# A change to a kernel

A Trainium2 kernel in Tile. Each change is traced through the code before it is run; then its result is given, and at the end why.

## The inputs

From the reference program:

~~~python
D_MODEL = 1024
BATCH = 1
SEQ = 512
DEPTH = 1
SSM_HEADS = 16
SSM_HEAD_DIM = 64
SSM_WIDTH = SSM_HEADS * SSM_HEAD_DIM
SSM_GROUPS = 2
SSM_STATE = 128
CONV_WIDTH = 4
CHUNK = 128
CONV_DIM = SSM_WIDTH + 2 * SSM_GROUPS * SSM_STATE
ATT_HEADS = 16
ATT_HEAD_DIM = 64
ATT_WIDTH = ATT_HEADS * ATT_HEAD_DIM
Q_BLOCK = 128
MIX_WIDTH = SSM_WIDTH + ATT_WIDTH
D_FF = 4 * D_MODEL
SPLITS = [SSM_WIDTH,
          SSM_WIDTH + CONV_DIM,
          SSM_WIDTH + CONV_DIM + SSM_HEADS,
          SSM_WIDTH + CONV_DIM + SSM_HEADS + ATT_WIDTH,
          SSM_WIDTH + CONV_DIM + SSM_HEADS + 2 * ATT_WIDTH,
          SSM_WIDTH + CONV_DIM + SSM_HEADS + 3 * ATT_WIDTH]
IN_COLS = SPLITS[-1] + ATT_HEADS
DEEPNORM_ALPHA = (2.0 * DEPTH) ** 0.25
DEEPNORM_BETA = (8.0 * DEPTH) ** -0.25
LN_EPS = 1e-5
RMS_EPS = 1e-5
HEAD_DIM = 64
N_Q_HEADS = 8
N_KV_HEADS = 2
Q_REP = N_Q_HEADS // N_KV_HEADS
ATTN_WIDTH = N_Q_HEADS * HEAD_DIM
KV_WIDTH = N_KV_HEADS * HEAD_DIM
WINDOW = 128
def setup_inputs(seed=0):
    out = dict(first_inputs(seed))
    for name, value in second_inputs(seed + 1).items():
        if name != "x":
            out[name + "_2"] = value
    return out
def setup_inputs(seed=0):
    import zlib
    import numpy as np
    out = dict(_drawn_inputs(seed))
    spreads = {}
    factors = {'conv_b': 6.241,
     'ln1_b': 2.981,
     'ln2_b': 3.117,
     'b_in_2': 3.012,
     'sinks_2': 50.595,
     'ln_v_g_2': 5.92,
     'ln_v_b_2': 25.869,
     'b_spatial_2': 4.199,
     'b_router_2': 3.664,
     'b_gate_2': 8.0,
     'b_up_2': 8.0,
     'b_down_2': 6.376,
     'ln2_b_2': 2.851,
     'b_out_2': 2.905}
    for name, (base, spread) in spreads.items():
        noise = np.random.default_rng([zlib.crc32(name.encode()), seed]).standard_normal(out[name].shape)
        drawn = base * np.exp(spread * noise) if base else spread * noise
        out[name] = __import__('jax').numpy.asarray(drawn.astype(out[name].dtype))
    for name, factor in factors.items():
        out[name] = (out[name] * factor).astype(out[name].dtype)
    return out
~~~

## The kernel

This version passes the check below. Parts that the changes do not touch are left out, as marked.

~~~python
import math
from contextlib import ExitStack
import numpy as np
import concourse.bass as bass
import concourse.tile as tile
from concourse import mybir
from concourse.masks import make_identity
from concourse._compat import with_exitstack
F32 = mybir.dt.float32
F32R = mybir.dt.float32r
BF16 = mybir.dt.bfloat16
I32 = mybir.dt.int32
U32 = mybir.dt.uint32
AF = mybir.ActivationFunctionType
OP = mybir.AluOpType
AX = mybir.AxisListType
PSUM = bass.MemoryType.PSUM
DRAM = bass.MemoryType.DRAM
P = 128
T = 512
D = 1024
# ... lines 22 to 25 left out
E = 32
# ... lines 27 to 39 left out
def tile_kernel(ctx, tc, I, out, dbg=None):
    nc = tc.nc
    dve, act, pool, pe, sp = nc.vector, nc.scalar, nc.gpsimd, nc.tensor, nc.sync
    def dump(name, ap, idx=None):
        if dbg and name in dbg:
            d = dbg[name] if idx is None else dbg[name][idx]
            sp.dma_start(d, ap)
    const = ctx.enter_context(tc.tile_pool(name="const", bufs=1))
    dram = ctx.enter_context(tc.tile_pool(name="dram", bufs=1, space=DRAM))
    early = ExitStack()
    wring = early.enter_context(tc.tile_pool(name="wring", bufs=1))
    keep = early.enter_context(tc.tile_pool(name="keep", bufs=1))
    cols = const.tile([P, NCOL], F32, name="cols")
    sp.dma_start(cols, I["cols"])
    def col(name, j=0, parts=P):
        o, w = COLS[name]
        return cols[:parts, o + j:o + j + 1]
    ident = const.tile([P, P], F32, name="ident")
    make_identity(nc, ident)
    ones = const.tile([P, P], F32, name="ones")
    dve.memset(ones, 1.0)
    epsc = const.tile([P, 1], F32, name="epsc")
    dve.memset(epsc, EPS)
    iota_e = const.tile([P, E], F32, name="iota_e")
# ... lines 64 to 69 stand in the diff
    pool.memset(strict, 1.0)
    pool.affine_select(strict, strict, pattern=[[1, P]], compare_op=OP.is_gt, fill=0.0, base=0,
                       channel_multiplier=-1)
    onesb = const.tile([P, P], BF16, name="onesb")
    pool.memset(onesb, 1.0)
    mod = const.tile([P, 48], F32, name="mod")
    modp = const.tile([P, 48], F32, name="modp")
    fcol = const.tile([P, 16], F32, name="fcol")
    ysr = [keep.tile([P, T + 4], F32, name=f"ys{j}") for j in range(8)]
    ys = [t[:, 4:] for t in ysr]
    def load_w(src, shape=(8, P)):
        w = wring.tile([P, *shape], F32, name="wraw", tag="wraw", bufs=3)
        sp.dma_start(w, src)
        return w
    def split_w(w, shape=(8, P)):
        h = wring.tile([P, *shape], F32R, name="wh", tag="wh", bufs=2)
        l = wring.tile([P, *shape], F32R, name="wl", tag="wl", bufs=2)
        act.copy(h, w)
# ... lines 88 to 90 left out
        pe.matmul(ps, wh, xh, start=first, stop=False)
        pe.matmul(ps, wh, xl, start=False, stop=False)
        pe.matmul(ps, wl, xh, start=False, stop=last)
# ... lines 94 to 108 left out
    def mix(a_, b_, nb):
        live = [a_, b_]
        while live:
            for g, n in ((a_, 1), (b_, nb)):
# ... lines 113 to 120 left out
    def proj(src, ps, xh, xl, rate=0, gen=None, at=()):
        wh, wl = split_w(load_w(src))
        n = len(xh)
        for k in range(n):
            mm3(ps, wh[:, k], wl[:, k], xh[k], xl[k], k == 0, k == n - 1)
            pump(rate)
            if k in at:
# ... lines 128 to 131 left out
    def row_bcast(ps, cl):
        for c in range(4):
            pe.transpose(ps[:, c * P:(c + 1) * P], cl[:, c:c + 1].to_broadcast([P, P]), ident)
    def rms_rstd(pool_, bankf, acc, dst):
        ps = bankf("prms")
        col_sums(ps, 0, acc)
        c4 = pool_.tile([P, 4], F32, name="rmsc", tag="rmsc", bufs=2)
        act.activation(c4, ps[:, :4], AF.Sqrt, bias=epsc, scale=1.0 / D)
        dve.reciprocal(c4, c4)
        yield
        ps = bankf("prms")
        row_bcast(ps, c4)
        act.copy(dst, ps)
    class Norm:
# ... lines 146 to 150 left out
        def add(self, j, r):
# ... lines 152 to 164 left out
        def finish(self):
            ps = self.bank("pns")
            col_sums(ps, 0, self.S)
            col_sums(ps, 4, self.Q)
            c = self.pool.tile([P, 12], F32, name="nc")
            dve.tensor_scalar(c[:, :8], ps[:, :8], 1.0 / D, None, op0=OP.mult)
            dve.tensor_mul(c[:, 8:], c[:, :4], c[:, :4])
            dve.tensor_sub(c[:, 4:8], c[:, 4:8], c[:, 8:])
            act.activation(c[:, 4:8], c[:, 4:8], AF.Sqrt, bias=epsc)
            dve.reciprocal(c[:, 4:8], c[:, 4:8])
            dve.scalar_tensor_tensor(c[:, 8:], c[:, :4], -1.0, c[:, 4:8], op0=OP.mult, op1=OP.mult)
            self.r, self.m = self.bank("pnr"), self.bank("pnm")
            row_bcast(self.r, c[:, 4:8])
            row_bcast(self.m, c[:, 8:])
# ... lines 179 to 187 left out
    def bank(name, parts=P):
        return pp.tile([P, T], F32, name=name, tag="bank")
# ... lines 190 to 204 left out
    with tc.tile_pool(name="pa0", bufs=1) as pa:
# ... lines 206 to 219 left out
    pool.affine_select(upper, upper, pattern=[[1, P]], compare_op=OP.is_ge, fill=0.0, base=0, channel_multiplier=-1)
    cmask = bcp.tile([P, P], F32, name="cmask")
    dve.memset(cmask, 0.0)
    pool.affine_select(cmask, cmask, pattern=[[1, P]], compare_op=OP.is_ge, fill=NEG, base=0, channel_multiplier=-1)
# ... lines 224 to 246 left out
        ps = bank("pz")
# ... lines 248 to 251 left out
    pf = pf_ctx.enter_context(tc.tile_pool(name="pf", bufs=1, reuse_waits="tile"))
    ND = 34
    def dt_chain(pd):
        def small(name, w=128):
# ... lines 256 to 266 left out
        act.activation(e_, e_, AF.Exp, scale=-1.0)
# ... lines 268 to 307 left out
        rows = pf.tile([32, T], F32, name="rows", tag="u_t")
# ... lines 309 to 312 left out
    def conv(j, raw, last=False):
# ... lines 314 to 317 left out
        for w in range(1, 4):
            dst = raw[:, 4:] if w == 3 else t
# ... lines 320 to 339 left out
        ps = bank("pbc")
# ... lines 341 to 345 left out
    def fox_s(j, b):
# ... lines 347 to 355 left out
        for qb in range(4):
# ... lines 357 to 362 left out
            mx = pf.tile([P, 4], F32, name="mx", tag="mx", bufs=8)
# ... lines 364 to 366 left out
            dve.tensor_tensor_reduce(out=pr[:, qb * P:], in0=ps[:, qb * P:nk], in1=cumd[:, qb], scale=1.0,
                                     scalar=mx[:, 0:1] if qb else NEG, op0=OP.subtract, op1=OP.max,
                                     accum_out=mx[:, 1:2])
# ... lines 370 to 397 left out
        for kb in range(1, 4):
# ... lines 399 to 460 left out
    px = px_ctx.enter_context(tc.tile_pool(name="px", bufs=1, reuse_waits="tile"))
# ... lines 462 to 466 left out
    def ssm_prep():
# ... lines 468 to 490 left out
        for c in range(4):
            xes = []
            for hf in range(2):
# ... lines 494 to 500 left out
                if c < 3:
                    xe = px.tile([P, 512], F32, name="xe", tag="csb", bufs=4)
# ... lines 503 to 563 left out
    pr2 = ctx.enter_context(tc.tile_pool(name="pr2", bufs=1, side="right", reuse_waits="tile"))
    def big(name, i):
        return pr2.tile([P, D], F32, name=name, tag=f"big{i}")
# ... lines 567 to 579 left out
        ps = bank("pb_")
# ... lines 581 to 588 left out
    with tc.tile_pool(name="p2", bufs=1, reuse_waits="tile") as p2:
# ... lines 590 to 621 left out
    with tc.tile_pool(name="pfi", bufs=1, reuse_waits="tile") as pfi:
# ... lines 623 to 646 left out
    with tc.tile_pool(name="pfo", bufs=1, reuse_waits="tile") as pfo:
        def ff_k(k):
            fh = pfo.tile([P, T], F32R, name="fh", tag="fh", bufs=5)
            fl = pfo.tile([P, T], F32R, name="fl", tag="fl", bufs=5)
# ... lines 651 to 658 left out
        for g in range(2):
            pso = [bank("pfo") for _ in range(4)]
            held = []
            for kk in range(16):
                wh, wl = split_w(load_w(I["w_fo"][g, kk], shape=(2, 512)), shape=(2, 512))
                for k2 in range(2):
                    k = 2 * kk + k2
                    held.append((k, wh[:, k2], wl[:, k2], *ff_k(k)))
                    if k < 28:
                        held_k, wh_, wl_, fh, fl = held.pop()
# ... lines 669 to 680 left out
    sb = pm_ctx.enter_context(tc.tile_pool(name="p4", bufs=1, reuse_waits="tile"))
    pin_ctx = ExitStack()
    pin = pin_ctx.enter_context(tc.tile_pool(name="pin", bufs=1, reuse_waits="tile"))
    m2 = sb.tile([P, 2, 2 * P], F32, name="m2")
    dve.memset(m2, 0.0)
    pool.affine_select(m2[:, :, :P], m2[:, :, :P], pattern=[[0, 2], [1, P]], compare_op=OP.is_gt, fill=NEG, base=0,
                       channel_multiplier=-1)
    pool.affine_select(m2[:, :, P:], m2[:, :, P:], pattern=[[0, 2], [-1, P]], compare_op=OP.is_ge, fill=NEG, base=0,
                       channel_multiplier=1)
# ... lines 690 to 697 left out
        ln12.append(pr2.tile([P, D], F32, name="ln12", tag="wada", bufs=2))
        sp.dma_start(ln12[i][:, None, :], I["ln12"][i:i + 1].partition_broadcast(P))
    iota_pt = pr2.tile([P, 1], F32, name="iota_pt")
    dve.tensor_scalar(iota_pt, iota_p, float(T), None, op0=OP.add)
# ... lines 702 to 706 left out
    selr = pr2.tile([P, E], F32R, name="selr")
# ... lines 708 to 712 left out
    bgu = const.tile([P, D], F32R, name="bgu", tag="csil")
# ... lines 714 to 724 left out
    pool.affine_select(wsp, wsp, pattern=[[0, 8], [1, P]], compare_op=OP.is_ge, fill=0.0, base=0,
                       channel_multiplier=-1)
# ... lines 727 to 759 left out
        for hf in range(2):
# ... lines 761 to 768 left out
        ps = bank("pvt2")
# ... lines 770 to 773 left out
    def att_s(j, b, n0, box):
        kv, h = j // 2, 2 * j + b
        r = slice(b * 64, b * 64 + 64)
        ps = bank("ps2")
        pr = pin.tile([P, 2, 2 * P], F32, name="pr2", tag="pr2", bufs=3)
# ... lines 779 to 789 left out
        for i in range(2):
            sl = slice(max(i * 2 * P, o0), (i + 1) * 2 * P)
# ... lines 792 to 802 left out
    def att_v(j, b, n0, box, yp):
# ... lines 804 to 809 left out
        pt = pin.tile([P, 4, P], F32, name="pt2", tag="pt2", bufs=2)
        act.copy(pt[:, o0 // P:], pst[:, o0:].rearrange("p (c n) -> p c n", n=P))
        yield
        for i in range(2):
            n = n0 + i
            for kk in range(2 if n else 1):
                kb = n - kk
                pe.matmul(yp[r, n * P:(n + 1) * P], vt2[:, kb, kv * 64:kv * 64 + 64],
                          pt[:, 2 * i + 1 - kk], start=kk == 0, stop=kk == 1 or n == 0)
        yield
    def att_all():
        items = [(j, b, n0) for j in range(4) for b in range(2) for n0 in (0, 2)]
        box, yps = [], {}
        for i in range(len(items) + 2):
            if i < len(items):
                att_s(*items[i], box)
                yield
            if i >= 2:
# ... lines 828 to 830 left out
                yield from att_v(j, b, n0, box, yps[j])
                if b == 1 and n0 == 2:
                    act.copy(mix_h(j), yps[j])
                    dve.tensor_sub(mixL[j], yps[j], mixH[j].bitcast(F32))
                    dump("att2", mixH[j].bitcast(F32), j)
    def gate_j(j):
        ps = bank("pgt")
        for c in range(4):
            pe.transpose(ps[:, c * P:(c + 1) * P], gel[j][:, c * P:(c + 1) * P], ident)
# ... lines 840 to 843 left out
        dve.tensor_reduce(gs[:, 0], ps8, axis=AX.X, op=OP.add)
        dve.tensor_scalar(gs[:, 0], gs[:, 0], 1.0 / 64, None, op0=OP.mult)
        dve.tensor_sub(gx, ps8, gs[:, 0].unsqueeze(2).to_broadcast([P, 8, 64]))
        act.square(gq, gx)
        yield
        dve.tensor_reduce(gs[:, 1], gq, axis=AX.X, op=OP.add)
        act.activation(gs[:, 1], gs[:, 1], AF.Sqrt, bias=epsc, scale=1.0 / 64)
        dve.reciprocal(gs[:, 1], gs[:, 1])
        yield
        dve.tensor_mul(gx, gx, gs[:, 1].unsqueeze(2).to_broadcast([P, 8, 64]))
        gx4 = gx.rearrange("p (c a) d -> p c (a d)", c=4)
        dve.tensor_mul(gx4, gx4, lnv[:, 0:1, j * P:(j + 1) * P].to_broadcast([P, 4, P]))
        dve.tensor_add(gx4, gx4, lnv[:, 1:2, j * P:(j + 1) * P].to_broadcast([P, 4, P]))
        yield
        yield
        ps = bank("psg")
# ... lines 860 to 866 left out
        dve.tensor_add(o.rearrange("p (c n) -> p c n", c=4), ps.rearrange("p (c n) -> p c n", c=4),
                       bsp[:, j:j + 1].to_broadcast([P, 4, P]))
# ... lines 869 to 871 left out
    for i in range(8):
        ps = bank("pj2")
        proj(I["w_in2"][i], ps, x2H, x2L, 1)
        if i < 2:
            act.activation(qt2[2 + i], ps, AF.Identity, bias=bq[:, 2 + i:3 + i], scale=0.125)
        elif i < 4:
            act.activation(gel[i], ps, AF.Gelu_apprx_tanh, bias=col("b_in2", 10 + i))
        else:
            act.activation(ug[i - 4], ps, AF.Gelu_apprx_tanh, bias=col("b_in2", 2 + i))
    drain()
    for j in range(4):
        dve.tensor_mul(sg_[j], sg_[j], ug[j])
        dump("sgu", sg_[j], j)
        act.copy(mix_h(4 + j), sg_[j])
        dve.tensor_sub(mixL[4 + j], sg_[j], mixH[4 + j].bitcast(F32))
    pin_ctx.close()
    pm_ctx.close()
    NR1, NR = 11, 14
# ... lines 890 to 896 stand in the diff
                yield name, e, kk
        for i in range(E + 1):
            if i < E:
                yield from mat("w_gate", i)
                yield from mat("w_up", i)
            if i > 0:
                yield from mat("w_down", i - 1)
    regs = {}
    raw_it = raw_order()
    ring = list(range(NR))
    def raw_tile():
        ring.append(ring.pop(0))
        return (er1 if ring[-1] < NR1 else sb).tile([P, 2, D], F32, name="eraw", tag=f"eraw{ring[-1]}")
    def raw_dma(raw, name, e, kk, late=False):
        last = e == E - 1
        if e >= PRE:
            if e not in regs:
                regs[e] = sp.value_load(permi[0:1, e:e + 1], min_val=0, max_val=E - 1)
            e = regs[e]
        src = I[name][bass.ds(e, 1), kk * 256:(kk + 1) * 256, :]
        src = src.rearrange("a (k p) f -> p (a k) f", p=P)
        if late:
            tc.keep_in_program_order(pool.dma_start(raw, src))
        else:
            halves = 2 if (name, kk) == ("w_down", 3) and last else 1
            for q in range(halves):
                ks = slice(2 * q // halves, 2 * (q + 1) // halves)
                sp.dma_start(raw[:, ks], src[:, ks])
    def top_up(n, late=False):
        while len(raws) < n:
            item = next(raw_it, None)
            if item is None:
                return
            raw = raw_tile()
            raw_dma(raw, *item, late)
            raws.append(raw)
    hd = dram.tile([T, D], F32, name="hd")
    accd = dram.tile([T + P, D], F32, name="accd")
    pso = [[bank("po2") for hf in range(2)] for c in range(4)]
    def out2_res(c):
        for hf in range(2):
            for k in range(4):
                pe.matmul(pso[c][hf][:, k * P:(k + 1) * P], x2[4 * hf + k][:, c * P:(c + 1) * P], ident,
                          start=False, stop=False, skip_group_check=True)
    def out2(k, c, w):
        tk = slice(c * P, (c + 1) * P)
        for hf in range(2):
            s_ = slice(hf * 512, (hf + 1) * 512)
            for i, (a_, b_) in enumerate(((mixH, w[0]), (mixL, w[0]), (mixH, w[1]))):
                pe.matmul(pso[c][hf], a_[k][:, tk], b_[:, s_], start=k == 0 and i == 0, stop=k == 7 and i == 2,
                          skip_group_check=True)
    wo = {}
    for k in range(8):
        wo[k] = split_w(load_w(I["w_o2r"][k], shape=(D,)), shape=(D,))
# ... lines 951 to 958 left out
    def out2_end(c):
        for k in (6, 7):
            out2(k, c, wo[k])
    NV = 6
    top = sm.tile([P, 4, 8], F32, name="top")
    tix = sm.tile([P, 4, 8], U32, name="tix")
    tif = sm.tile([P, 4, 4], F32, name="tif")
    lg = sm.tile([P, 4, E], F32, name="lg")
# ... lines 967 to 974 stand in the diff
    def ln3_stats(c):
        bs = sm.tile([P, 2, 6], F32, name="bs", tag="bs", bufs=2)
        mv = mvs[c]
        for hf in range(2):
            dve.bn_stats(bs[:, hf], pso[c][hf])
        dve.bn_aggr(mv[:, :2], bs)
        act.activation(mv[:, 1:2], mv[:, 1:2], AF.Sqrt, bias=epsc)
        dve.reciprocal(mv[:, 1:2], mv[:, 1:2])
        dve.scalar_tensor_tensor(mv[:, 2:3], mv[:, 0:1], -1.0, mv[:, 1:2], op0=OP.mult, op1=OP.mult)
    def ln3(c):
        mv = mvs[c]
        ht[c] = big("ht", c)
        for hf in range(2):
            s_ = slice(hf * 512, (hf + 1) * 512)
            h_ = ht[c][:, s_]
            if c < 2:
                act.activation(h_, pso[c][hf], AF.Identity, bias=mv[:, 2:3], scale=mv[:, 1:2])
                dve.tensor_mul(h_, h_, ln12[0][:, s_])
                pool.tensor_add(h_, h_, ln12[1][:, s_])
            else:
                dve.scalar_tensor_tensor(h_, pso[c][hf], mv[:, 0:1], ln12[0][:, s_], op0=OP.subtract, op1=OP.mult)
                dve.scalar_tensor_tensor(h_, h_, mv[:, 1:2], ln12[1][:, s_], op0=OP.mult, op1=OP.add)
        sp.dma_start(hd[c * P:(c + 1) * P, :], ht[c])
        dump("h2", ht[c], c)
    def route(c):
        hTc = sm.tile([P, 8, P], F32, name="hTc", tag="up" if c % 2 else "gt")
        for q in range(2):
            ps = bank("pht")
            for k in range(4):
                kk = 4 * q + k
                pe.transpose(ps[:, k * P:(k + 1) * P], ht[c][:, kk * P:(kk + 1) * P], ident)
            act.copy(hTc[:, 4 * q:4 * q + 4], ps.rearrange("p (k n) -> p k n", k=4))
        ps = bank("plg")
# ... lines 1008 to 1013 left out
        dve.tensor_tensor(oh[:, 4 * c:4 * c + 4], iota_e[:, None, :].to_broadcast([P, 4, E]),
                          tif[:, c].unsqueeze(2).to_broadcast([P, 4, E]), op=OP.is_equal)
        dve.tensor_reduce(sel[:, c], oh[:, 4 * c:4 * c + 4].rearrange("p k e -> p e k"), axis=AX.X, op=OP.add)
# ... lines 1017 to 1027 left out
    sb = ctx.enter_context(tc.tile_pool(name="t2", bufs=1, reuse_waits="tile"))
# ... lines 1029 to 1036 left out
    ps = bank("ppos")
    for c in range(4):
        for i in range(c + 1):
            pe.matmul(ps[:, c * E:(c + 1) * E], strict if i == c else onesb, selb[:, i], start=i == 0, stop=i == c)
    for i in range(4):
        pe.matmul(ps[:, 4 * E:5 * E], onesb, selb[:, i], start=i == 0, stop=i == 3)
    dve.scalar_tensor_tensor(posm, ps[:, :4 * E].rearrange("p (c e) -> p c e", c=4), 1.0, sel, op0=OP.add, op1=OP.mult)
    dve.tensor_copy(cnt, ps[:, 4 * E:5 * E])
    pps.close()
    pg = ctx.enter_context(tc.tile_pool(name="t2ps", bufs=1, space=PSUM, reuse_waits="tile"))
# ... lines 1047 to 1053 stand in the diff
        dve.tensor_add(t[:, 0], pv[:, :, 0], pv[:, :, 1])
# ... lines 1055 to 1083 stand in the diff
            src_ = src[:, :, lo:hi] if q == 0 else d_
# ... lines 1085 to 1115 stand in the diff
        l = sb.tile([P, D], F32R, name="el", tag="el", bufs=4)
        act.copy(h, raw_k)
        (pool if ns[0] < 4 else dve).tensor_sub(l, raw_k, h.bitcast(F32))
        ns[0] += 1
        return h, l
    want, cap, lent = [0], [NR], []
    def ring_slot(i, shape, dtype=F32):
        return (er1 if i < NR1 else sb).tile(shape, dtype, name="lent", tag=f"eraw{i}")
    def ring_tile(shape, dtype=F32):
# ... lines 1125 to 1129 left out
    def ring_k(k):
        if k % 2 == 0:
            box["raw"] = raws.pop(0)
        yield box["raw"][:, k % 2]
        if k % 2:
            if want[0]:
                want[0] -= 1
                cap[0] -= 1
                lent.append(ring.pop(0))
            top_up(cap[0])
    def loop_k(name, er):
        box["raw"] = []
        def load():
            raw = ring_tile([P, 2, D])
            kk = box["n"]
            box["n"] += 1
            src = I[name][bass.ds(er, 1), kk * 256:(kk + 1) * 256, :]
            sp.dma_start(raw, src.rearrange("a (k p) f -> p (a k) f", p=P))
            box["raw"].append(raw)
        def get(k):
            if k == 0:
                box["n"] = 0
            if k % 2 == 0:
                load()
            yield box["raw"][-1][:, k % 2]
        return get
    def expert_mm(xs, pss, bias=None, sel_=None, mid=None, get=ring_k):
        if bias is not None:
            r = slice(64 * bias, 64 * bias + 64)
            for ps in pss:
                for hf in range(2):
                    pe.matmul(ps[:, hf], sel_[r].to_broadcast([64, P]), bgu[r, hf * 512:(hf + 1) * 512],
                              start=True, stop=False)
        for k in range(8):
            for go in (mid or {}).get(k, ()):
                go()
            for raw in get(k):
                h, l = split_k(raw)
            for (xh, xl), ps in zip(xs, pss):
                for hf in range(2):
                    s_ = slice(hf * 512, (hf + 1) * 512)
# ... lines 1171 to 1179 stand in the diff
        h, l = [operand(tag + n) for n in "HL"] if isinstance(tag, str) else tag
        n = 8 // cuts
        for q in range(cuts):
            ks = slice(q * n, (q + 1) * n)
            for k in range(q * n, (q + 1) * n):
                pe.transpose(ps[:, k], src[:, k * P:(k + 1) * P], ident)
# ... lines 1186 to 1197 stand in the diff
    def epi_gate(pG, g=None):
        g = sm.tile([P, D], F32, name="gt", tag="gt") if g is None else g
        dve.tensor_scalar(g, pG.rearrange("p a b -> p (a b)"), 7.0, None, op0=OP.min)
        act.activation(g, g, AF.Silu, scale=1.702)
        return g
    def epi_up(pU, g, u_=None):
        u_ = sm.tile([P, D], F32, name="up", tag="up") if u_ is None else u_
# ... lines 1205 to 1211 stand in the diff
            ny[0] += 1
# ... lines 1213 to 1228 stand in the diff
            dve.tensor_copy(pb[:, :d_], pa[:, :d_])
            dve.tensor_add(pb[:, d_:], pa[:, d_:], pa[:, :NB - d_])
            pa = pb
# ... lines 1232 to 1244 stand in the diff
            mt = sm.tile([P, NQ, NB], F32, name="mt", tag="gt")
            dve.tensor_tensor(mt, it16[:, q0:q0 + NQ].unsqueeze(2).to_broadcast([P, NQ, NB]),
                              rk[:, None, :].to_broadcast([P, NQ, NB]), op=OP.is_equal)
            for q in range(2):
                m_ = sm.tile([P, NQ, NB], F32, name="mt2", tag="up")
                dve.tensor_mul(m_, mt, codes[:, q:q + 1].to_broadcast([P, NQ, NB]))
                dve.tensor_reduce(tbl[:, q, q0:q0 + NQ], m_, axis=AX.X, op=OP.add)
        tbi = sb.tile([P, 2, NI], I32, name="tbi")
# ... lines 1253 to 1262 stand in the diff
        me = sb.tile([P, E], F32, name="me")
# ... lines 1264 to 1270 stand in the diff
        tw = sb.tile([P, 4, NV], BF16, name="tw")
        dve.tensor_copy(tw[:, :, 0:3], tv[:, :, 0, 0:3])
        gd = sb.tile([P, 4], F32, name="gd")
        dve.tensor_copy(gd, pe4[:, 1])
        for q in range(3):
            dve.tensor_copy(tw[:, :, 3 + q], gd)
            if q < 2:
                dve.tensor_sub(gd, gd, tw[:, :, 3 + q])
        oh = onehot(pe4[:, 0])
        ps = pg.tile([P, NV], F32, name="pidx2", tag="pt", bufs=1)
        for c in range(4):
            pe.matmul(ps, oh[:, c], tw[:, c], start=c == 0, stop=c == 3)
        slot_tok(ps[:, None, 0:3], 1, ig, is_)
        slot_gate(ps[:, None, 3:6], 1, gc)
        dve.tensor_scalar(se, rowe, eb[:, 0:1], None, op0=OP.is_equal)
# ... lines 1286 to 1288 left out
    def block(er, cl):
        prepare(cl, ixB[:, 0:1], ixB[:, 1:2], gcB, seB)
        xg = sm.tile([P, D], F32, name="xgB", tag="gt")
        xgather(ixB[:, 0:1], xg)
        x = transposed(xg, "A")
        pG = psum2("G")
        expert_mm([x], [pG], 0, seB, get=loop_k("w_gate", er))
        gs_ = epi_gate(pG)
        pU = psum2("U")
        expert_mm([x], [pU], 1, seB, get=loop_k("w_up", er))
        hid = epi_up(pU, gs_)
        h = transposed(hid, "B", 1.0 / 1.702)
        pD = psum2("D")
        expert_mm([h], [pD], get=loop_k("w_down", er))
        finish(pD, gcB, ixB[:, 1:2], sm.tile([P, D], F32, name="yB", tag="gt"))
    box = {}
    psg_ = pg.tile([P, 2, 2, 3], F32, name="pidx", tag="pt", bufs=1)
    ohs = [onehot(posm[:, :, e]) for e in range(2)]
# ... lines 1307 to 1309 left out
    slot_tok(psg_[:, 0], 2, idxg[:, 0:2], idxs[:, 0:2])
    xg_ = xg_of(0)
    box["xg"] = xg_of(1)
    for c in range(5):
        tc.keep_in_program_order(pool.dma_start(accd[c * P:(c + 1) * P, :], ht[c % 4]))
# ... lines 1315 to 1317 left out
    dve.tensor_sub(gx_, top[:, :, :4], top[:, :, 0:1].to_broadcast([P, 4, 4]))
    act.activation(gx_, gx_, AF.Exp)
    dve.tensor_reduce(gsum, gx_, axis=AX.X, op=OP.add)
    dve.tensor_scalar(gsum, gsum, ALPHA, None, op0=OP.mult)
    dve.reciprocal(gsum, gsum)
    dve.tensor_mul(gx_, gx_, gsum.unsqueeze(2).to_broadcast([P, 4, 4]))
    ohg = sm.tile([P, 16, E], F32, name="ohg", tag="gt")
    dve.tensor_mul(ohg, oh, gx_.rearrange("p c k -> p (c k)").unsqueeze(2).to_broadcast([P, 16, E]))
    dve.tensor_reduce(gates, ohg.rearrange("p (c k) e -> p c e k", c=4), axis=AX.X, op=OP.add)
    split_gates(0, PRE, gates)
    psg_ = pg.tile([P, 2, 3], F32, name="pidx", tag="D", bufs=1)
    for e in range(2):
        for c in range(4):
            pe.matmul(psg_[:, e], ohs[e][:, c], tv[:, c, e, 3:6], start=c == 0, stop=c == 3)
    slot_gate(psg_, 2, gsl[:, 0:2])
    box["x"] = transposed(xg_, "A", cuts=4)
# ... lines 1334 to 1346 stand in the diff
        box["W"] = ring_slot(lent[1], [P, 2, D])
        xgather(idxg[:, E:], box["W"][:, 0])
    def two_x():
        box["x2"] = transposed(box["W"][:, 0], (box["C"][:, 0], box["C"][:, 1]))
    def two_h():
        box["h2"] = transposed(box["W"][:, 1], (box["C"][:, 0], box["C"][:, 1]), 1.0 / 1.702)
        give_back(lent[1])
    gT = sb.tile([3 * E, T], F32R, name="gT")
    u_ = None
    for e in range(E):
        x, two = [box["x"]], e == PS
        pG = [psum2("G")]
        if two:
            x.append(box["x2"])
            pG.append(psum2("U"))
        if e == PS - 4:
            at = sb.tile([P, 4], F32, name="at2")
            dve.tensor_scalar(at, posP[:, :, PS], float(P), None, op0=OP.subtract)
            idx_group(PS, 1, at, E)
            want[0] = 2
        if e == PS - 2:
# ... lines 1368 to 1381 stand in the diff
            tbl, tbi, niv = table()
        elif e == 24 + 1:
            ps = pg.tile([P, 512], F32, name="pgT", tag="pt", bufs=1)
            g3 = sm.tile([P, 4, 3, E], F32, name="g3", tag="gt")
            dve.tensor_copy(g3, gates.unsqueeze(2).to_broadcast([P, 4, 3, E]))
            for c in range(4):
                pe.transpose(ps[:3 * E, c * P:(c + 1) * P], g3[:, c].rearrange("p a e -> p (a e)"), ident)
            act.copy(gT, ps[:3 * E])
            r = slice(2 * E, 3 * E)
            dve.tensor_sub(gT[r], ps[r], gT[r].bitcast(F32))
        if e == E - 3:
            want[0] = 3
        elif e == E - 2:
            b0, bdn, lnr = (ring_slot(lent.pop(), sh, d_) for sh, d_ in
                            (([3 * E, D], F32), ([3 * E, D], F32R), ([P, 2, D], F32)))
            for q in range(3):
                sp.dma_start(b0[q * E:(q + 1) * E], I["b_down"])
            act.copy(bdn, b0)
            r = slice(E, 2 * E)
# ... lines 1401 to 1412 stand in the diff
            h, pD = [box["h"]], [psum2("D")]
# ... lines 1414 to 1424 stand in the diff
        u_ = nu
    pD = psum2("D")
    expert_mm([box["h"]], [pD])
    gcol = gsl[:, E - 1:E]
    tokf = sb.tile([P, 1], F32, name="tokf")
    dve.tensor_copy(tokf, idxs[:, E - 1:E])
    iot = sm.tile([P, T], F32, name="iot", tag="gt")
    pool.iota(iot, pattern=[[1, T]], base=0, channel_multiplier=0, allow_small_or_imprecise_dtypes=True)
    S = ring_tile([P, T], F32R)
    dve.tensor_scalar(S, iot, tokf, None, op0=OP.is_equal)
    rs = [ring_tile([P, D]) for c in range(4)]
    yh, yl = [ring_tile([P, 2, 512], F32R) for i in range(2)]
    for hf in range(2):
        act.mul(yh[:, hf], pD[:, hf], gcol)
        dve.scalar_tensor_tensor(yl[:, hf], pD[:, hf], gcol, yh[:, hf].bitcast(F32), op0=OP.mult, op1=OP.subtract)
    epsa = sb.tile([P, 1], F32, name="epsa")
    dve.memset(epsa, EPS / ALPHA ** 2)
    def last_norm():
        for c in range(4):
            sp.dma_start(rs[c], accd[c * P:(c + 1) * P, :])
        for c in range(4):
            tk = slice(c * P, (c + 1) * P)
            ps = psum2(("G", "U", "pt", "D")[c])
            for hf in range(2):
                s_ = slice(hf * 512, (hf + 1) * 512)
                pe.matmul(ps[:, hf], gT[:, tk], bdn[:, s_], start=True, stop=False)
                pe.matmul(ps[:, hf], ident, rs[c][:, s_], start=False, stop=False)
                pe.matmul(ps[:, hf], S[:, tk], yh[:, hf], start=False, stop=False)
                pe.matmul(ps[:, hf], S[:, tk], yl[:, hf], start=False, stop=True)
            bs = sm.tile([P, 2, 6], F32, name="bs", tag="bs", bufs=2)
            mv = mvs[c]
            for hf in range(2):
                dve.bn_stats(bs[:, hf], ps[:, hf])
            dve.bn_aggr(mv[:, :2], bs)
            act.activation(mv[:, 1:2], mv[:, 1:2], AF.Sqrt, bias=epsa)
            dve.reciprocal(mv[:, 1:2], mv[:, 1:2])
            dve.scalar_tensor_tensor(mv[:, 2:3], mv[:, 0:1], -1.0, mv[:, 1:2], op0=OP.mult, op1=OP.mult)
            for hf in range(2):
                s_ = slice(hf * 512, (hf + 1) * 512)
                r = rs[c][:, s_]
                act.activation(r, ps[:, hf], AF.Identity, bias=mv[:, 2:3], scale=mv[:, 1:2])
# ... lines 1466 to 1472 left out
    n_items = nc.values_load(niv[0:1, 0:1], min_val=0, max_val=NI)
    ring[:] = ring[:NR - 10]
    with tc.For_i(0, n_items, 1) as it:
        er = sp.value_load(tbi[0:1, 0, bass.ds(it, 1)], min_val=0, max_val=E - 1)
        block(er, bass.ds(it, 1))
        is_last = nc.values_load(tbi[0:1, 1, bass.ds(it, 1)], min_val=0, max_val=1)
        with tc.For_i(0, is_last, 1) as it2:
            last_norm()
def host(inputs):
    A = {k: np.asarray(v) for k, v in inputs.items()}
    c = np.ascontiguousarray
    r = {}
    x = A["x"][0]
    r["xT"] = c(x.T.reshape(8, P, T).transpose(1, 0, 2))
    r["c"] = c(A["c"])
    r["w_ada"] = c(A["w_ada"][0].T.reshape(48, P, D))
    w_in = A["w_in"][0]
    def blocks(w, kc=8):
        return c(w.reshape(kc, P, -1, P).transpose(2, 1, 0, 3))
# ... lines 1492 to 1558 left out
~~~

## The check

Each version is built for the chip and then run in the instruction-level simulator with its race detector on. The run must end, and the outputs must be finite and agree with the reference within bounds. A version can fail by a data race, a semaphore race, a deadlock, NaN or inf, wrong values, a read of memory that it has not written, or a refusal by the build. The simulator fills memory that was never written with NaN and refuses most reads of bytes that still belong to an earlier tile. Tile gives a tile its slot at its first write; tiles of one tag take their slots in the order in which the code first writes them, while other ready work may be reordered; a deadlock over slots is found when the kernel is built.

## Change 1, to the kernel above

~~~diff
--- before.py
+++ after.py
@@ -64,6 +64,8 @@
     pool.iota(iota_e, pattern=[[1, E]], base=0, channel_multiplier=0, allow_small_or_imprecise_dtypes=True)
     iota_r = const.tile([P, P], BF16, name="iota_r")
     pool.iota(iota_r, pattern=[[1, P]], base=1, channel_multiplier=0, allow_small_or_imprecise_dtypes=True)
+    iota_r2 = const.tile([P, P], BF16, name="iota_r2")
+    pool.iota(iota_r2, pattern=[[0, 2], [1, 64]], base=1, channel_multiplier=0, allow_small_or_imprecise_dtypes=True)
     iota_p = const.tile([P, 1], F32, name="iota_p")
     pool.iota(iota_p, pattern=[[0, 1]], base=0, channel_multiplier=1, allow_small_or_imprecise_dtypes=True)
     strict = const.tile([P, P], BF16, name="strict")
@@ -890,7 +892,8 @@
     er1 = ctx.enter_context(tc.tile_pool(name="er1", bufs=1, side="right", reuse_waits="tile"))
     sm = ctx.enter_context(tc.tile_pool(name="t2s", bufs=1, side="right", reuse_waits="tile"))
     raws = []
-    PRE, PS = 4, 18
+    PRE, PS, NL = 4, 17, 14
+    small = [e >= PRE and e % 2 == 0 for e in range(E)]
     def raw_order():
         def mat(name, e):
             for kk in range(4):
@@ -967,8 +970,8 @@
     oh = sm.tile([P, 16, E], BF16, name="oh")
     sel = sm.tile([P, 4, E], F32, name="sel")
     selb = sm.tile([P, 4, E], BF16, name="selb")
-    posm = sm.tile([P, 4, E], F32, name="posm")
-    gates = sm.tile([P, 4, E], F32, name="gates")
+    posg = sm.tile([P, 4, 2, E], F32, name="posg")
+    posm, gates = posg[:, :, 0], posg[:, :, 1]
     cnt = sm.tile([P, E], F32, name="cnt")
     ht = [None] * 4
     mvs = [sm.tile([P, 3], F32, name=f"mv{c}") for c in range(4)]
@@ -1047,7 +1050,9 @@
     idxg = sb.tile([P, E + 1], I32, name="idxg")
     idxs = sb.tile([P, E + 1], I32, name="idxs")
     gsl = sb.tile([P, E + 1], F32, name="gsl")
-    def slot_tok(ps, n, ig, is_):
+    hfc = sb.tile([P, 1], F32, name="hfc")
+    dve.tensor_scalar(hfc, iota_p, 64.0, None, op0=OP.is_ge)
+    def slot_tok(ps, n, ig, is_, halves=()):
         pv = sb.tile([P, n, 3], F32, name="pvi", tag=f"pvi{n}", bufs=2)
         t = sb.tile([P, 3, n], F32, name="tmpi", tag=f"tmpi{n}", bufs=2)
         dve.tensor_copy(pv, ps)
@@ -1055,29 +1060,48 @@
         dve.tensor_copy(ig, t[:, 0])
         dve.tensor_scalar(t[:, 2], pv[:, :, 2], -1.0, 1.0, op0=OP.mult, op1=OP.add)
         dve.scalar_tensor_tensor(is_, t[:, 2], iota_pt, t[:, 0], op0=OP.mult, op1=OP.add)
+        for i in halves:
+            dve.scalar_tensor_tensor(t[:, 1, i:i + 1], t[:, 2, i:i + 1], iota_pt, t[:, 0, i:i + 1], op0=OP.mult,
+                                     op1=OP.add)
+            dve.scalar_tensor_tensor(is_[:, i:i + 1], t[:, 1, i:i + 1], 2.0, hfc, op0=OP.mult, op1=OP.add)
     def slot_gate(ps, n, gc):
         pv = sb.tile([P, n, 3], F32, name="pvg", tag=f"pvg{n}", bufs=2)
         dve.tensor_copy(pv, ps)
         dve.tensor_add(gc, pv[:, :, 0], pv[:, :, 1])
         dve.tensor_add(gc, gc, pv[:, :, 2])
-    def onehot(at):
+    def onehot(at, rows=None):
         oh = sb.tile([P, 4, P], BF16, name="ohr", tag="ohr", bufs=2)
         for c in range(4):
-            dve.tensor_scalar(oh[:, c], iota_r, at[:, c:c + 1], None, op0=OP.is_equal)
+            dve.tensor_scalar(oh[:, c], iota_r if rows is None else rows, at[:, c:c + 1], None, op0=OP.is_equal)
         return oh
     def idx_group(g0, n, at=None, to=None):
         ps = pg.tile([P, n, NV], F32, name="pidx", tag="pt", bufs=1)
         for e in range(g0, g0 + n):
-            oh = onehot((posm if e < PRE else posP)[:, :, e] if at is None else at)
+            oh = onehot((posm if e < PRE else posP)[:, :, e] if at is None else at, iota_r2 if small[e] else None)
             for c in range(4):
                 pe.matmul(ps[:, e - g0], oh[:, c], tv[:, c, e], start=c == 0, stop=c == 3)
         sl = slice(g0, g0 + n) if to is None else slice(to, to + 1)
-        slot_tok(ps[:, :, 0:3], n, idxg[:, sl], idxs[:, sl])
+        slot_tok(ps[:, :, 0:3], n, idxg[:, sl], idxs[:, sl], [i for i in range(n) if small[g0 + i]])
         slot_gate(ps[:, :, 3:6], n, gsl[:, sl])
-    posP = sb.tile([P, 4, E], F32, name="posP")
+    posP = sb.tile([P, 4, E], F32, name="posP", tag="posP")
     selP = sb.tile([P, E], F32R, name="selP")
     permi = sb.tile([P, E], I32, name="permi")
-    mx = sb.tile([P, E], F32, name="mx")
+    permf = sb.tile([P, 2, E], F32, name="permf")
+    rks = sb.tile([P, E], F32, name="rks")
+    rowe = sb.tile([P, 1], F32, name="rowe")
+    for q in range(4):
+        pool.iota(rowe[q * E:(q + 1) * E], pattern=[[0, 1]], base=0, channel_multiplier=1,
+                  allow_small_or_imprecise_dtypes=True)
+    pool.iota(rks[:, :PRE], pattern=[[1, PRE]], base=0, channel_multiplier=0, allow_small_or_imprecise_dtypes=True)
+    rk2 = rks[:, PRE:].rearrange("p (i j) -> p i j", j=2)
+    nb = (PS - PRE + 1) // 2
+    for o_, n_, j_, base, step in ((0, nb, 1, PRE + nb - 1, -1), (nb, NL - nb, 1, PRE + nb, 1), (0, NL, 0, PRE + NL, 1)):
+        pool.iota(rk2[:, o_:o_ + n_, j_], pattern=[[step, n_]], base=base, channel_multiplier=0,
+                  allow_small_or_imprecise_dtypes=True)
+    caps = sb.tile([P, E], F32, name="caps")
+    pool.memset(caps, float(P))
+    pool.memset(caps[:, PRE:].rearrange("p (i j) -> p i j", j=2)[:, :, 0], 64.0)
+    pool.memset(caps[:, PS:PS + 1], 2.0 * P)
     def split_gates(lo, hi, src):
         d_ = sm.tile([P, 4, E], F32, name="gd3", tag="up")[:, :, lo:hi]
         for q in range(3):
@@ -1085,31 +1109,36 @@
             dve.tensor_copy(tv[:, :, lo:hi, 3 + q], src_)
             if q < 2:
                 dve.tensor_sub(d_, src_, tv[:, :, lo:hi, 3 + q])
-    def exchange():
-        w = sm.tile([P, 16, E], F32, name="xw", tag="gt")
-        perm, keep, xe, t, gatP = w[:, 0], w[:, 1], w[:, 2], w[:, 4:8], w[:, 8:12]
-        dve.tensor_scalar(perm, cnt, float(P), -1024.0, op0=OP.is_gt, op1=OP.mult)
-        dve.tensor_add(perm, perm, iota_e)
-        dve.tensor_reduce(xe[:, 0:1], perm[:, PRE:], axis=AX.X, op=OP.min)
-        dve.tensor_scalar(xe[:, 1:2], xe[:, 0:1], 0.0, None, op0=OP.is_lt)
-        dve.scalar_tensor_tensor(xe[:, 0:1], xe[:, 0:1], 1024.0 - PS, xe[:, 1:2], op0=OP.add, op1=OP.mult)
-        dve.tensor_scalar(xe[:, 0:1], xe[:, 0:1], float(PS), None, op0=OP.add)
-        dve.tensor_scalar(mx, iota_e, xe[:, 0:1], None, op0=OP.is_equal)
-        dve.tensor_scalar(keep, mx, -1.0, 1.0, op0=OP.mult, op1=OP.add)
-        dve.tensor_mul(perm, iota_e, keep)
-        dve.scalar_tensor_tensor(perm, mx, float(PS), perm, op0=OP.mult, op1=OP.add)
-        dve.tensor_copy(perm[:, PS:PS + 1], xe[:, 0:1])
-        dve.tensor_copy(permi, perm)
-        dve.tensor_scalar(selP, perm, rowe, None, op0=OP.is_equal)
-        mb, kb = (m_[:, None, :].to_broadcast([P, 4, E]) for m_ in (mx, keep))
-        for src, dst in ((posm, posP), (gates, gatP)):
-            dve.tensor_mul(t, src, mb)
-            dve.tensor_reduce(xe[:, 4:8], t, axis=AX.X, op=OP.add)
-            dve.tensor_mul(t, src[:, :, PS:PS + 1].to_broadcast([P, 4, E]), mb)
-            dve.tensor_mul(dst, src, kb)
-            dve.tensor_add(dst, dst, t)
-            dve.tensor_copy(dst[:, :, PS], xe[:, 4:8])
-        split_gates(PRE, E, gatP)
+    def ranks():
+        w = sm.tile([P, 4, E], F32, name="xw", tag="gt")
+        key, t, kc = w[:, 0], w[:, 1], w[:, 2]
+        dve.scalar_tensor_tensor(key, cnt, 64.0, iota_e, op0=OP.mult, op1=OP.subtract)
+        dve.tensor_scalar(key[:, :PRE], iota_e[:, :PRE], -1.0, 1e6, op0=OP.mult, op1=OP.add)
+        for i, src in enumerate((key, cnt)):
+            dve.scalar_tensor_tensor(t, src, 1.0, selr.bitcast(F32), op0=OP.mult, op1=OP.mult, accum_out=kc[:, i:i + 1])
+        dve.tensor_copy(cntc, kc[:, 1:2])
+        dve.tensor_scalar(t, key, kc[:, 0:1], None, op0=OP.is_gt)
+        dve.tensor_reduce(kc[:, 2:3], t, axis=AX.X, op=OP.add)
+        dve.tensor_scalar(selP, rks, kc[:, 2:3], None, op0=OP.is_equal)
+        ps = pg.tile([2 * E, T], F32, name="ppgT", tag="pt", bufs=1)
+        box["posgT"] = posgT = sm.tile([2 * E, T], F32, name="posgT", tag="up")
+        for c in range(4):
+            pe.transpose(ps[:, c * P:(c + 1) * P], posg[:, c].rearrange("p a e -> p (a e)"), ident)
+        act.copy(posgT, ps)
+    def places():
+        sf, posgT = selP.bitcast(F32), box["posgT"]
+        ps = pg.tile([P, 5, 2, E], F32, name="pposP", tag="pt", bufs=1)
+        for i, src in enumerate((rowe, cntc)):
+            pe.matmul(ps[:, 4, i], src[:E].to_broadcast([E, P]), sf[:E], start=True, stop=True)
+        for c in range(4):
+            for i in range(2):
+                r = slice(i * E, (i + 1) * E)
+                pe.matmul(ps[:, c, i], posgT[r, c * P:(c + 1) * P], sf[r], start=True, stop=True)
+        dve.tensor_copy(permf, ps[:, 4])
+        dve.tensor_copy(permi, permf[:, 0])
+        dve.tensor_copy(posP, ps[:, :4, 0])
+        split_gates(PRE, E, ps[:, :4, 1])
+    cntc = sb.tile([P, 1], F32, name="cntc")
     ns = [0]
     def split_k(raw_k):
         h = sb.tile([P, D], F32R, name="eh", tag="eh", bufs=4)
@@ -1171,9 +1200,22 @@
                     pe.matmul(ps[:, hf], xh[:, k], h[:, s_], start=k == 0 and bias is None, stop=False)
                     pe.matmul(ps[:, hf], xl[:, k], h[:, s_], start=False, stop=False)
                     pe.matmul(ps[:, hf], xh[:, k], l[:, s_], start=False, stop=k == 7)
-    places = {"AH": (sb, "AH"), "AL": (sb, "AL"), "BH": (pr2, "big2"), "BL": (pr2, "big3")}
+    def expert_mm64(x, ps, bias=None, sel_=None, mid=None):
+        for hf in range(2):
+            if bias is not None:
+                r = slice(64 * bias, 64 * bias + 64)
+                pe.matmul(ps[hf * 64:(hf + 1) * 64, 0], sel_[r].bitcast(F32).to_broadcast([64, 64]),
+                          bgu[r, hf * 512:(hf + 1) * 512].bitcast(F32), start=True, stop=False)
+        for k in range(8):
+            for go in (mid or {}).get(k, ()):
+                go()
+            for raw in ring_k(k):
+                for hf in range(2):
+                    pe.matmul(ps[hf * 64:(hf + 1) * 64, 0], x[:, k], raw[:, hf * 512:(hf + 1) * 512],
+                              start=k == 0 and bias is None, stop=k == 7)
+    places_ = {"AH": (sb, "AH"), "AL": (sb, "AL"), "BH": (pr2, "big2"), "BL": (pr2, "big3")}
     def operand(name):
-        pool_, tag = places[name]
+        pool_, tag = places_[name]
         return pool_.tile([P, 8, P], F32R, name=name, tag=tag)
     def transposed(src, tag, scale=1.0, cuts=1):
         ps = pg.tile([P, 8, P], F32, name="pt_", tag="pt", bufs=1)
@@ -1186,12 +1228,30 @@
             act.mul(h[:, ks], ps[:, ks], scale)
             dve.scalar_tensor_tensor(l[:, ks], ps[:, ks], scale, h[:, ks].bitcast(F32), op0=OP.mult, op1=OP.subtract)
         return h, l
+    def whole(tag):
+        pool_, t = places_[tag + "H"]
+        return pool_.tile([P, 8, 64], F32, name=tag + "W", tag=t)
+    def x_small(xg, tag):
+        ps = pg.tile([P, 8, 64], F32, name="pt_", tag="pt", bufs=1)
+        o = whole(tag)
+        for k in range(8):
+            pe.transpose(ps[:, k], xg[:64, k * P:(k + 1) * P], ident[:64, :64])
+        act.copy(o, ps)
+        return o
+    def h_small(u_, tag, scale):
+        ps = pg.tile([P, 4, 2, 64], F32, name="pt_", tag="pt", bufs=1)
+        o = whole(tag)
+        for k in range(4):
+            pe.transpose(ps[:, k].rearrange("p b n -> p (b n)"), u_[:, k * P:(k + 1) * P], ident)
+        act.mul(o.rearrange("p (b j) n -> p j b n", b=2), ps, scale)
+        return o
     def xgather(gi, xg):
         pool.indirect_dma_start(out=xg, out_offset=None, in_=hd[:, :],
                                 in_offset=bass.IndirectOffsetOnAxis(ap=gi, axis=0))
     def xg_of(e):
         xg = pr2.tile([P, D], F32, name="xg", tag="wada", bufs=2)
-        xgather(idxg[:, e:e + 1], xg)
+        n = 64 if small[e] else P
+        xgather(idxg[:n, e:e + 1], xg[:n])
         return xg
     def psum2(tag):
         return pg.tile([P, 2, 512], F32, name="ps_" + tag, tag=tag, bufs=1)
@@ -1205,7 +1265,24 @@
         dve.tensor_scalar(u_, pU.rearrange("p a b -> p (a b)"), 7.0, -7.0, op0=OP.min, op1=OP.max)
         dve.scalar_tensor_tensor(u_, u_, 1.0, g, op0=OP.add, op1=OP.mult)
         return u_
+    def epi_gate64(pG):
+        g = sm.tile([P, D], F32, name="gt", tag="gt")[:, :512]
+        dve.tensor_scalar(g, pG[:, 0], 7.0, None, op0=OP.min)
+        act.activation(g, g, AF.Silu, scale=1.702)
+        return g
+    def epi_up64(pU, g):
+        u_ = sm.tile([P, D], F32, name="up", tag="up")[:, :512]
+        dve.tensor_scalar(u_, pU[:, 0], 7.0, -7.0, op0=OP.min, op1=OP.max)
+        dve.scalar_tensor_tensor(u_, u_, 1.0, g, op0=OP.add, op1=OP.mult)
+        return u_
     ny = [0]
+    accd2 = accd[:, :].rearrange("t (a d) -> (t a) d", a=2)
+    def finish64(pD, gcol, si):
+        y = big("yo", ny[0] % 2)[:, :512]
+        ny[0] += 1
+        act.mul(y, pD[:, 0], gcol)
+        pool.indirect_dma_start(out=accd2, out_offset=bass.IndirectOffsetOnAxis(ap=si, axis=0),
+                                in_=y, in_offset=None, compute_op=OP.add)
     def finish(pD, gcol, si, y=None):
         if y is None:
             y = big("yo", ny[0] % 2)
@@ -1213,16 +1290,17 @@
         act.mul(y, pD.rearrange("p a b -> p (a b)"), gcol)
         pool.indirect_dma_start(out=accd[:, :], out_offset=bass.IndirectOffsetOnAxis(ap=si, axis=0),
                                 in_=y, in_offset=None, compute_op=OP.add)
-    NI = 16
+    NI = 24
     def table():
-        NB = 3 * E
-        fl = sb.tile([P, NB], F32, name="fl")
-        for b in range(3):
-            dve.tensor_scalar(fl[:, b * E:(b + 1) * E], cnt, float((b + 1) * P), None, op0=OP.is_gt)
-        dve.tensor_sub(mx, fl[:, :E], mx)
-        dve.tensor_scalar(fl[:, :E], mx, 0.0, None, op0=OP.max)
-        pa = sb.tile([P, NB], F32, name="pfa")
-        dve.tensor_copy(pa, fl)
+        NB = 4 * E
+        fl = sb.tile([P, NB], F32, name="fl", tag="posP")
+        codes = sb.tile([P, 2, NB], F32, name="codes")
+        for b in range(4):
+            o_ = slice(b * E, (b + 1) * E)
+            dve.tensor_copy(codes[:, 0, o_], permf[:, 0])
+            dve.tensor_scalar(codes[:, 1, o_], caps, float(b * P), None, op0=OP.add)
+            dve.tensor_tensor(fl[:, o_], permf[:, 1], codes[:, 1, o_], op=OP.is_gt)
+        pa = fl
         d_ = 1
         while d_ < NB:
             pb = sb.tile([P, NB], F32, name="pfb", tag="pfb", bufs=2)
@@ -1232,13 +1310,10 @@
             d_ *= 2
         niv = sb.tile([P, 1], I32, name="niv")
         dve.tensor_copy(niv, pa[:, NB - 1:NB])
-        rk = sb.tile([P, NB], F32, name="rk")
+        rk = fl
         dve.tensor_mul(rk, pa, fl)
         it16 = sb.tile([P, NI], F32, name="it16")
         pool.iota(it16, pattern=[[1, NI]], base=1, channel_multiplier=0, allow_small_or_imprecise_dtypes=True)
-        codes = sb.tile([P, 2, NB], F32, name="codes")
-        pool.iota(codes[:, 0], pattern=[[0, 3], [1, E]], base=0, channel_multiplier=0, allow_small_or_imprecise_dtypes=True)
-        pool.iota(codes[:, 1], pattern=[[P, 3], [0, E]], base=P, channel_multiplier=0, allow_small_or_imprecise_dtypes=True)
         tbl = sb.tile([P, 2, NI], F32, name="tbl")
         NQ = 8
         for q0 in range(0, NI, NQ):
@@ -1253,10 +1328,6 @@
         dve.tensor_copy(tbi[:, 0], tbl[:, 0])
         dve.tensor_scalar(tbi[:, 1], it16, pa[:, NB - 1:NB], None, op0=OP.is_equal)
         return tbl, tbi, niv
-    rowe = sb.tile([P, 1], F32, name="rowe")
-    for q in range(4):
-        pool.iota(rowe[q * E:(q + 1) * E], pattern=[[0, 1]], base=0, channel_multiplier=1,
-                  allow_small_or_imprecise_dtypes=True)
     def prepare(cl, ig, is_, gc, se):
         eb = sb.tile([P, 2], F32, name="eb")
         dve.tensor_copy(eb, tbl[:, :, cl].rearrange("p a b -> p (a b)"))
@@ -1264,7 +1335,7 @@
         dve.tensor_scalar(me, iota_e, eb[:, 0:1], None, op0=OP.is_equal)
         pe4 = sb.tile([P, 2, 4], F32, name="pe4")
         for q, src in enumerate((posm, gates)):
-            m_ = sb.tile([P, 4, E], F32, name="mpe")
+            m_ = sm.tile([P, 4, E], F32, name="mpe", tag="up")
             dve.tensor_mul(m_, src, me[:, None, :].to_broadcast([P, 4, E]))
             dve.tensor_reduce(pe4[:, q], m_, axis=AX.X, op=OP.add)
         dve.tensor_scalar(pe4[:, 0], pe4[:, 0], eb[:, 1:2], None, op0=OP.subtract)
@@ -1334,13 +1405,13 @@
     top_up(NR)
     def next_x(e, tag):
         def go():
-            box["x"] = transposed(box["xg"], tag)
+            box["x"] = x_small(box["xg"], tag) if small[e + 1] else transposed(box["xg"], tag)
             if e + 2 < E:
                 box["xg"] = xg_of(e + 2)
         return go
-    def next_h(u_, tag):
+    def next_h(u_, tag, e):
         def go():
-            box["h"] = transposed(u_, tag, 1.0 / 1.702)
+            box["h"] = (h_small if small[e] else transposed)(u_, tag, 1.0 / 1.702)
         return go
     def two_gather():
         box["C"] = ring_slot(lent[0], [P, 2, 8, P], F32R)
@@ -1368,14 +1439,17 @@
             two_gather()
         mid = {}
         if e:
-            mid[1] = [next_h(u_, "A")]
+            mid[1] = [next_h(u_, "A", e - 1)]
         if e == PS + 1:
             mid[3] = [two_h]
         sel_ = (selr if e < PRE else selP)[:, e:e + 1]
-        expert_mm(x, pG, 0, sel_, mid)
+        if small[e]:
+            expert_mm64(x[0], pG[0], 0, sel_, mid)
+        else:
+            expert_mm(x, pG, 0, sel_, mid)
         if e == 0:
             idx_group(2, 2)
-            exchange()
+            ranks()
         elif e <= 14:
             idx_group(2 + 2 * e, 2)
         elif e == 24:
@@ -1401,12 +1475,17 @@
             dve.tensor_sub(bdn[r], b0[r], bdn[r].bitcast(F32))
             for i in range(2):
                 sp.dma_start(lnr[:, i:i + 1, :], I["ln22"][i:i + 1].partition_broadcast(P))
-        gs_ = [epi_gate(pG[0])]
+        gs_ = [(epi_gate64 if small[e] else epi_gate)(pG[0])]
         if two:
             gs_.append(epi_gate(pG[1], box["W"][:, 0]))
         pU = [psum2("G"), psum2("U")] if two else [psum2("U")]
-        expert_mm(x, pU, 1, sel_, None if e else {4: [next_x(0, "B")]})
-        nu = epi_up(pU[0], gs_[0])
+        if small[e]:
+            expert_mm64(x[0], pU[0], 1, sel_)
+        else:
+            expert_mm(x, pU, 1, sel_, None if e else {4: [next_x(0, "B")]})
+        if e == 0:
+            places()
+        nu = (epi_up64 if small[e] else epi_up)(pU[0], gs_[0])
         if two:
             epi_up(pU[1], gs_[1], box["W"][:, 1])
         if e:
@@ -1414,11 +1493,15 @@
             if e == PS + 1:
                 h.append(box["h2"])
                 pD.append(psum2("G"))
-            mid = {4: [next_x(e, "B")]} if e + 1 < E else {5: [next_h(nu, "B")]}
+            mid = {4: [next_x(e, "B")]} if e + 1 < E else {5: [next_h(nu, "B", e)]}
             if e == PS - 1:
                 mid[6] = [two_x]
-            expert_mm(h, pD, mid=mid)
-            finish(pD[0], gsl[:, e - 1:e], idxs[:, e - 1:e])
+            if small[e - 1]:
+                expert_mm64(h[0], pD[0], mid=mid)
+                finish64(pD[0], gsl[:, e - 1:e], idxs[:, e - 1:e])
+            else:
+                expert_mm(h, pD, mid=mid)
+                finish(pD[0], gsl[:, e - 1:e], idxs[:, e - 1:e])
             if e == PS + 1:
                 finish(pD[1], gsl[:, E:], idxs[:, E:])
                 give_back(lent[0])
~~~

### Trace

1. Hunks in order.
- `iota_r2` (const, BF16): 1..64 twice.
- `PS` 18→17, `NL=14`, `small[e]` for even e ≥ 4.
- `posm`, `gates` become views of `posg` [P,4,2,E].
- `hfc`; `slot_tok(halves)` writes index 2·t+half; `onehot(rows)`.
- `permf`, `rks`, `caps`, `rowe` moved up; `posP` gets tag "posP".
- `exchange` replaced by `ranks` and `places`: sm tags "gt", "up", PSUM tag "pt"; `cntc`.
- `expert_mm64`, `whole`, `x_small`, `h_small`; `xg_of` gathers 64 rows.
- `epi_gate64`, `epi_up64`, `finish64` through `accd2`.
- `table`: NI 24, NB 128, `fl` on tag "posP", `rk = fl`.
- `prepare`: `m_` on sm tag "up".
- Main loop: dispatch on `small`; `ranks()` after gate 0, `places()` after up 0.

2. Order at e=0: gate matmuls, `idx_group(2, 2)`, `ranks()`, `epi_gate`, up matmuls with `next_x(0,"B")` at k=4, `places()`, `epi_up`. Tag "gt": `xw` dies inside `ranks` (its results go to `cntc`, `selP`), then `g` takes the slot. Tag "up": `posgT` is written in `ranks`, last read by the matmuls of `places`; `gd3` in `split_gates` follows, then `u_`. Each reader depends only on earlier work. Tag "pt": `pidx`, `ppgT` (freed by `act.copy(posgT, ps)`), `pt_` of `transposed`, `pposP` (freed by `split_gates`). The chain is linear and has no slot cycle.

3. Are moved reads served in time? `next_x(0)` calls `xg_of(2)`; `idxg[:, 2:4]` comes from `idx_group(2, 2)` on `posm`. At e=1, `idx_group(4, 2)` reads `posP` and `tv[..., 3:6]`, written by `places` at e=0. `xg_of(e+2)` at trip e needs the group written at trip e/2, which is earlier: e=2 reads column 4, written at e=1; e=29 reads 31, written at e=14 (`idx_group(30, 2)`). `cntc` and `rowe` are defined before the calls run.

4. `ranks`. `key = 64·cnt − e` is distinct per expert; the first four get 1e6 − e, ranks 0..3. `kc[:,0]` sums `key·selr`, the key of expert p mod 32, provided `selr` is the one-hot its use as `sel_` implies; lines 708 to 712 that write it are left out. `rks`: nb = (17−4+1)//2 = 7. Odd slots, pairs 0..6: base 10, step −1, so slot 5→10, slot 17→4, which is PS with the busiest of experts 4 to 31. Pairs 7..13: 11..17. Even slots: 18..31. All 32 columns are written and form a permutation. `selP[p, s] = (rks[s] == rank)`. The `accum_out` on `scalar_tensor_tensor` is new in the printed code; the Trainium skill does not say whether this form is refused.

5. `places`, PSUM layout. `ps` is [P,5,2,32] fp32, 1280 B per partition, one bank. Every matmul is `start=True, stop=True`, so clearing bits harms no open group and each writes its own 32 columns. `ppgT` transposes `posg[:, c]` as [128, 64] to 64 partitions: rows 0..31 `posm`, 32..63 `gates`. `sf[r]` and `posgT[r]` start on the same partition.

6. `places`, row tiles. The loop issues
`pe.matmul(ps[:, c, i], posgT[r, c*P:(c+1)*P], sf[r], ...)` with `r = slice(i*E, (i+1)*E)`.
c=0: i=0 has K=32 at partitions 0..31, row tile (0,0), columns 0..31; i=1 has K=32 at partitions 32..63, row tile (32,0), columns 32..63. Both write all 128 partitions of the same bank. c=3 repeats this at columns 192..255. The Trainium skill page "TensorE: Matmul & The Clock Gate" states that small-K matmuls sliced into distinct row groups run concurrently, starting a few ns apart; program order of start and end does not keep them from overlapping. The Trainium skill page "PSUM — Partial Sum Buffer" states that two TensorE writes from different row tiles of one tiling mode into one bank and quadrant collide, and that software must synchronise them. Is anything between the two? The outputs are disjoint columns, so no data dependency joins i=0 and i=1, and Tile gives two TensorE instructions on one bank only queue order. No wait or intervening instruction is written. The pairs (c,1)→(c+1,0), and the last `sf[:E]` matmul into `ps[:, 4, 1]` followed by (0,0) then (0,1), stand likewise. This is an unordered same-bank pair of writes, met on trip e=0.

7. `expert_mm64`. hf=0 writes partitions 0..63, hf=1 partitions 64..127 of bank 0: different column tiles, different quadrants, so each `start=True` clears only its own group. The bias matmul for "up" uses rows 64..127, followed by K=128 matmuls accumulating on the same elements; these share rows with it and depend on its output. Operands are F32 on both sides: `bitcast(F32)` for the bias, `whole` and `raw` for the rest. `ring_k` yields once per k and tops up after both matmuls are traced.

8. Layouts. `x_small`: in [64,128], out [128,64], reads only `xg[:64]`, the rows gathered. Gate output row b·64+n holds token n, features 512b..512b+511. `h_small`: `ps[p, k, b, n]` is feature 512b+128k+p; `o` chunk index b·4+j matches. Bank 1 of the G/U/D tiles is neither written nor read on small trips. `whole` takes 2 KiB in a 4 KiB tag.

9. Scatter. `iota_r2` maps slot r and r+64 to the same token. Index 2·t+`hfc`: token t gives rows 2t, 2t+1 of `accd2`, half 0 and half 1; an empty slot gives 2(512+p)+half, at most 2·639+1 = 1279, inside 1280 rows. All are unique within one DMA. `t[:, 1]` is scratch written before its read. `small[17]` and `small[31]` are false, so the double block and the final expert keep full indices.

10. `table` at e=24. `fl` [P,128] fp32 takes the slot of `posP`, whose last reads are at e=14 and e=13 (`PS − 4`). The prefix sum reads `fl` once at d_=1 and then alternates `pfb`; `rk = fl` overwrites in place afterwards, elementwise. Offsets are cap + 128b, and `prepare` subtracts them from `posm` of the real expert `permf[:,0]`. Each item stands for tokens above a cap; the 14 small slots hold the least loaded experts, and NI=24 bounds the items. NQ is 8: `mt` is 8·128·4 = 4096 B, equal to tag "gt".

11. `prepare` on tag "up" in `block`: the two `m_` tiles die before `epi_up` writes `u_`; `hid` is freed by `transposed`. Space growth is about 2 KiB per partition; the total cannot be formed from the printed lines.

12. Weighing. Indices, layouts and slot chains close. The one fault found is step 6: alternating row tiles (0,0) and (32,0) writing one PSUM bank with only queue order, at e=0, before any small-expert path runs. A build refusal of a new operand form or of space is possible but rests on nothing printed. The forecast is a PSUM bank conflict in `places`.

Verdict before the run: it fails with a data race (chance of passing: 33 in 100).

### Result

The version failed with a data race.

~~~text
PsumBankConflict: PSUM bank conflict (core 0): PE WRITE(pposP_9412) and the earlier PE WRITE(pposP_9412) both use PSUM bank 0, partitions 0-31, and nothing orders them: the earlier instruction is PE instruction #4693 and engine PE is only synchronized with PE instructions through #4666. PSUM collision: two Tensor Engine matmuls from different row tiles (stationary operands at SBUF partitions 0 and 32, tiling mode 32x128) write the same PSUM bank quadrant (partitions 0-127 and 0-127) without ordering. The PE array runs different row tiles of one tiling mode concurrently; on trn2 this is NRT error 1004 (PSUM_COLLISION) at 4 or more fp32 columns per matmul and silently wrong sums at 1-2 columns.
Prior Instruction I-9415 :  PE Matmult out=[dt.float32@pposP_9412_set:[[320, 128], [1, 32]]] in=[dt.float32@selP_9052_set:[[32, 32], [1, 32]], dt.float32@posgT_9295_set:[[512, 32], [1, 128]]] start_tensor_calc=True stop_tensor_calc=True tile_size=(32, 128) tile_position=(0, 0) 
Current Instruction I-9416 :  PE Matmult out=[dt.float32@pposP_9412_set+32:[[320, 128], [1, 32]]] in=[dt.float32@selP_9052_set+1024:[[32, 32], [1, 32]], dt.float32@posgT_9295_set+16384:[[512, 32], [1, 128]]] start_tensor_calc=True stop_tensor_calc=True tile_size=(32, 128) tile_position=(32, 0) 
~~~

## Trying a fix

Step 6 found this: I-9415 at tile_position (0, 0) and I-9416 at (32, 0) are its c=0 matmuls for i=0 and i=1, both writing `pposP_9412`, bank 0. The repair can have each bank written from one row tile; tag "pt" already spans two banks, so gates can take the second.

~~~diff
--- before.py
+++ after.py
@@ -1128,15 +1128,15 @@
     def places():
         sf, posgT = selP.bitcast(F32), box["posgT"]
-        ps = pg.tile([P, 5, 2, E], F32, name="pposP", tag="pt", bufs=1)
+        ps = pg.tile([P, 2, 512], F32, name="pposP", tag="pt", bufs=1)
         for i, src in enumerate((rowe, cntc)):
-            pe.matmul(ps[:, 4, i], src[:E].to_broadcast([E, P]), sf[:E], start=True, stop=True)
+            pe.matmul(ps[:, 0, P + i * E:P + (i + 1) * E], src[:E].to_broadcast([E, P]), sf[:E], start=True, stop=True)
         for c in range(4):
             for i in range(2):
                 r = slice(i * E, (i + 1) * E)
-                pe.matmul(ps[:, c, i], posgT[r, c * P:(c + 1) * P], sf[r], start=True, stop=True)
-        dve.tensor_copy(permf, ps[:, 4])
+                pe.matmul(ps[:, i, c * E:(c + 1) * E], posgT[r, c * P:(c + 1) * P], sf[r], start=True, stop=True)
+        dve.tensor_copy(permf, ps[:, 0, P:P + 2 * E].rearrange("p (i e) -> p i e", i=2))
         dve.tensor_copy(permi, permf[:, 0])
-        dve.tensor_copy(posP, ps[:, :4, 0])
-        split_gates(PRE, E, ps[:, :4, 1])
+        dve.tensor_copy(posP, ps[:, 0, :P].rearrange("p (c e) -> p c e", c=4))
+        split_gates(PRE, E, ps[:, 1, :P].rearrange("p (c e) -> p c e", c=4))
     cntc = sb.tile([P, 1], F32, name="cntc")
     ns = [0]
~~~

Bank 0 now receives only matmuls from partitions 0 to 31, and bank 1 only those from 32 to 63, so concurrent row tiles never share a bank. The tile grows to 4096 B, which `pt_` already takes under tag "pt", so PSUM does not grow. The views keep shapes [P, 2, E] and [P, 4, E]. The remaining risk is a later fault in the small-expert path, which the run had not reached; its layouts and indices close in the trace. Chance of passing: 77 in 100.

The patched version passed the check.

The run confirms that the order error is gone and that the small-expert path passes in the simulator; the patched version was not run on a chip. The patch cures the fault: each of the two row tiles in `places` has its own bank, so they may still overlap and no wait is added. It gives up nothing of the change and grows `pposP` only inside the size that tag "pt" already has. The hunks were tested together, not one by one.

## Why change 1 failed

The rule that decides the case comes from the Trainium skill page "PSUM — Partial Sum Buffer": different row tiles of one tiling mode may not write one bank and quadrant at once, and software must synchronise them. Before the change `exchange` did this work with `dve` instructions alone, so no matmul wrote a bank here. A chip would be harmed too: at 32 columns per matmul the page reports error 1004 (not run on a chip).

The trace in hindsight. Step 6 decided it, naming the very pair reported; step 5's 1280 B matches the 320-element row in the message. Within step 6, the last `sf[:E]` matmul and (0,0) share one row tile, so only its pairing with (0,1) is a case of the fault.

Step 4 rested on left-out lines for `selr`, step 10 assumed NI=24 suffices, step 11 formed no space total. Step 10's "the least loaded experts" holds only among experts 4 to 31, since `ranks` gives experts 0 to 3 the first ranks whatever their counts. Step 11's growth of "about 2 KiB per partition" is false: over the printed tiles the additions (`iota_r2`, `hfc`, `permf`, `rks`, `caps`, `cntc`, the larger `codes`, `pfb` and tables) are outweighed by what goes (`rk`, `pfa`, `mx`, the `mpe` tile, and `fl`, which now shares the slot of `posP`), so the sum falls slightly. Step 8's "neither written nor read on small trips" holds only for the small expert's own tiles: on those trips the down product of the odd expert before it fills both banks of the D tile. The build accepted `accum_out` on `scalar_tensor_tensor` and the space; the patched version's pass settles `selr` and NI for these inputs in the simulator.

To carry over. When a change adds matmuls of one tiling mode from different row tiles (here K=32 with operands at partitions 0 and 32), compute the PSUM bank and quadrants each output falls in: disjoint columns are not enough, and unless a wait or an explicit drain orders them, outputs of different row tiles must not share a bank and quadrant.
